# A change to a kernel

A Trainium2 kernel in Tile. Each change is traced through the code before it is run; then its result is given, and at the end why.

## The reference

~~~python
import jax, jax.numpy as jnp
from jax import lax
import numpy as np
D_MODEL = 1024
BATCH = 1
SEQ = 1024
DEPTH = 1
CHUNK = 64
HEAD_DIM = 64
RWKV_WIDTH = D_MODEL // 2
RWKV_HEADS = RWKV_WIDTH // HEAD_DIM
SC_WIDTH = D_MODEL // 4
SC_KERNEL = 3
CF_WIDTH = D_MODEL // 4
CF_KERNEL = 31
MIX_WIDTH = RWKV_WIDTH + SC_WIDTH + CF_WIDTH
IN_WIDTH = 3 * RWKV_WIDTH + 3 * SC_WIDTH + 2 * CF_WIDTH
DECAY_RANK = 64
ICLR_RANK = 64
GATE_RANK = 128
FFN_HIDDEN = ((8 * D_MODEL + 3 * 256 - 1) // (3 * 256)) * 256
NORM_EPS = 1e-6
LN_EPS = 1e-5
GN_EPS = 64e-5
kernel_name = "hymba_rwkv7_shortconv_conformer_trunk"
def rms_norm(x, g):
    x32 = x.astype(jnp.float32)
    y = x32 * lax.rsqrt(jnp.mean(x32 * x32, axis=-1, keepdims=True) + NORM_EPS)
    return (y * g.astype(jnp.float32)).astype(x.dtype)
def layer_norm(x, g, b):
    x32 = x.astype(jnp.float32)
    mu = jnp.mean(x32, axis=-1, keepdims=True)
    var = jnp.mean(jnp.square(x32 - mu), axis=-1, keepdims=True)
    y = (x32 - mu) * lax.rsqrt(var + LN_EPS)
    return (y * g.astype(jnp.float32) + b.astype(jnp.float32)).astype(x.dtype)
def token_shift(u):
    return jnp.pad(u[:, :-1], ((0, 0), (1, 0), (0, 0)))
def causal_dwconv(u, w):
    k_width, ch = w.shape
    return lax.conv_general_dilated(
        u, w[:, None, :].astype(u.dtype), window_strides=(1,), padding=[(k_width - 1, 0)],
        dimension_numbers=("NWC", "WIO", "NWC"), feature_group_count=ch)
def rwkv7_scan(r, w, k, v, a_vec, b_vec):
    xs = tuple(jnp.moveaxis(t, 1, 0) for t in (r, w, k, v, a_vec, b_vec))
    def step(S, inp):
        r_t, w_t, k_t, v_t, a_t, b_t = inp
        sa = jnp.einsum("bhij,bhj->bhi", S, a_t)
        S = S * w_t[:, :, None, :] + sa[..., None] * b_t[:, :, None, :] + v_t[..., None] * k_t[:, :, None, :]
        y = jnp.einsum("bhij,bhj->bhi", S, r_t)
        return S, y
    bsz, _, nh, nd = r.shape
    s0 = jnp.zeros((bsz, nh, nd, nd), jnp.float32)
    _, ys = lax.scan(step, s0, xs)
    return jnp.moveaxis(ys, 0, 1)
def rwkv7_group(h, rkv, mu_rkv, mu_wag, w0, w1, w2, a0, a1, a2, g1, g2, k_k, k_a, r_k, lnx_g, lnx_b):
    bsz, seq, _ = h.shape
    rkv = rkv + (token_shift(rkv) - rkv) * mu_rkv
    r, k, v = jnp.split(rkv, 3, axis=-1)
    dh = token_shift(h) - h
    xw = h + dh * mu_wag[0]
    xa = h + dh * mu_wag[1]
    xg = h + dh * mu_wag[2]
    w_log = -jax.nn.softplus(-(w0 + jnp.tanh(xw @ w1) @ w2).astype(jnp.float32)) - 0.5
    decay = jnp.exp(-jnp.exp(w_log))
    a = jax.nn.sigmoid((a0 + (xa @ a1) @ a2).astype(jnp.float32))
    g = jax.nn.sigmoid(xg @ g1) @ g2
    hs = lambda t: t.reshape(bsz, seq, RWKV_HEADS, HEAD_DIM)
    hp = lambda p: p.reshape(RWKV_HEADS, HEAD_DIM).astype(jnp.float32)
    r32, k32, v32 = (hs(t).astype(jnp.float32) for t in (r, k, v))
    a_h, w_h = hs(a), hs(decay)
    kk = k32 * hp(k_k)
    kk = kk / jnp.maximum(jnp.sqrt(jnp.sum(kk * kk, axis=-1, keepdims=True)), 1e-12)
    k32 = k32 * (1.0 + (a_h - 1.0) * hp(k_a))
    y = rwkv7_scan(r32, w_h, k32, v32, -kk, kk * a_h)
    mu = jnp.mean(y, axis=-1, keepdims=True)
    var = jnp.mean(jnp.square(y - mu), axis=-1, keepdims=True)
    y = (y - mu) * lax.rsqrt(var + GN_EPS)
    y = y * hp(lnx_g) + hp(lnx_b)
    bonus = jnp.sum(r32 * k32 * r_k.astype(jnp.float32), axis=-1, keepdims=True) * v32
    y = (y + bonus).reshape(bsz, seq, RWKV_WIDTH).astype(h.dtype)
    return y * g
def shortconv_group(sc_in, conv_w):
    gate_b, gate_c, u = jnp.split(sc_in, 3, axis=-1)
    return gate_b * causal_dwconv(gate_c * u, conv_w)
def conformer_group(cf_in, conv_w, conv_b, ln_g, ln_b):
    val, gate = jnp.split(cf_in, 2, axis=-1)
    u = val * jax.nn.sigmoid(gate)
    u = causal_dwconv(u, conv_w) + conv_b
    return jax.nn.silu(layer_norm(u, ln_g, ln_b))
def setup_inputs(seed: int = 0) -> dict:
    key = jax.random.key(seed)
    ks = iter(jax.random.split(key, 40))
    nrm = lambda shape, s: jax.random.normal(next(ks), shape, jnp.float32) * s
    unif = lambda shape: jax.random.uniform(next(ks), shape, jnp.float32)
    L = DEPTH
    return {
        "x": nrm((BATCH, SEQ, D_MODEL), 1.0),
        "w_in": nrm((L, D_MODEL, IN_WIDTH), D_MODEL ** -0.5),
        "mu_rkv": unif((L, 3 * RWKV_WIDTH)),
        "mu_wag": unif((L, 3, D_MODEL)),
        "w0": nrm((L, RWKV_WIDTH), 0.5),
        "w1": nrm((L, D_MODEL, DECAY_RANK), D_MODEL ** -0.5),
        "w2": nrm((L, DECAY_RANK, RWKV_WIDTH), 0.5 * DECAY_RANK ** -0.5),
        "a0": nrm((L, RWKV_WIDTH), 0.5),
        "a1": nrm((L, D_MODEL, ICLR_RANK), D_MODEL ** -0.5),
        "a2": nrm((L, ICLR_RANK, RWKV_WIDTH), 0.5 * ICLR_RANK ** -0.5),
        "g1": nrm((L, D_MODEL, GATE_RANK), D_MODEL ** -0.5),
        "g2": nrm((L, GATE_RANK, RWKV_WIDTH), GATE_RANK ** -0.5),
        "k_k": 0.85 + nrm((L, RWKV_WIDTH), 0.05),
        "k_a": 1.0 + nrm((L, RWKV_WIDTH), 0.05),
        "r_k": nrm((L, RWKV_HEADS, HEAD_DIM), 0.1),
        "lnx_g": 1.0 + nrm((L, RWKV_WIDTH), 0.05),
        "lnx_b": nrm((L, RWKV_WIDTH), 0.01),
        "sc_conv_w": nrm((L, SC_KERNEL, SC_WIDTH), SC_KERNEL ** -0.5),
        "cf_conv_w": nrm((L, CF_KERNEL, CF_WIDTH), CF_KERNEL ** -0.5),
        "cf_conv_b": nrm((L, CF_WIDTH), 0.01),
        "cf_ln_g": 1.0 + nrm((L, CF_WIDTH), 0.05),
        "cf_ln_b": nrm((L, CF_WIDTH), 0.01),
        "w_o": nrm((L, MIX_WIDTH, D_MODEL), MIX_WIDTH ** -0.5),
        "w_gate": nrm((L, D_MODEL, FFN_HIDDEN), D_MODEL ** -0.5),
        "w_up": nrm((L, D_MODEL, FFN_HIDDEN), D_MODEL ** -0.5),
        "w_down": nrm((L, FFN_HIDDEN, D_MODEL), FFN_HIDDEN ** -0.5),
        "pre_mix_g": 1.0 + nrm((L, D_MODEL), 0.05),
        "post_mix_g": 1.0 + nrm((L, D_MODEL), 0.05),
        "pre_ffn_g": 1.0 + nrm((L, D_MODEL), 0.05),
        "post_ffn_g": 1.0 + nrm((L, D_MODEL), 0.05),
    }
def reference(x, w_in, mu_rkv, mu_wag, w0, w1, w2, a0, a1, a2, g1, g2, k_k, k_a, r_k,
              lnx_g, lnx_b, sc_conv_w, cf_conv_w, cf_conv_b, cf_ln_g, cf_ln_b, w_o,
              w_gate, w_up, w_down, pre_mix_g, post_mix_g, pre_ffn_g, post_ffn_g):
    split_at = (3 * RWKV_WIDTH, 3 * RWKV_WIDTH + 3 * SC_WIDTH)
    for l in range(DEPTH):
        h = rms_norm(x, pre_mix_g[l])
        proj = h @ w_in[l]
        rkv, sc_in, cf_in = jnp.split(proj, split_at, axis=-1)
        y_rwkv = rwkv7_group(h, rkv, mu_rkv[l], mu_wag[l], w0[l], w1[l], w2[l], a0[l], a1[l], a2[l],
                             g1[l], g2[l], k_k[l], k_a[l], r_k[l], lnx_g[l], lnx_b[l])
        y_sc = shortconv_group(sc_in, sc_conv_w[l])
        y_cf = conformer_group(cf_in, cf_conv_w[l], cf_conv_b[l], cf_ln_g[l], cf_ln_b[l])
        mix = jnp.concatenate([y_rwkv, y_sc, y_cf], axis=-1) @ w_o[l]
        x = x + rms_norm(mix, post_mix_g[l])
        h2 = rms_norm(x, pre_ffn_g[l])
        f = (jax.nn.silu(h2 @ w_gate[l]) * (h2 @ w_up[l])) @ w_down[l]
        x = x + rms_norm(f, post_ffn_g[l])
    return x
_drawn_inputs = setup_inputs
def setup_inputs(seed=0):
    import zlib
    import numpy as np
    out = dict(_drawn_inputs(seed))
    spreads = {}
    factors = {'k_k': 64.0,
     'lnx_b': 21.553,
     'cf_conv_b': 7.924,
     'cf_ln_g': 2.705,
     'cf_ln_b': 22.234,
     'w1': 3.142,
     'w2': 3.128,
     'k_a': 3.255,
     'lnx_g': 4.107}
    for name, (base, spread) in spreads.items():
        noise = np.random.default_rng([zlib.crc32(name.encode()), seed]).standard_normal(out[name].shape)
        drawn = base * np.exp(spread * noise) if base else spread * noise
        out[name] = __import__('jax').numpy.asarray(drawn.astype(out[name].dtype))
    for name, factor in factors.items():
        out[name] = (out[name] * factor).astype(out[name].dtype)
    return out
~~~

## The kernel

This version passes the check below. Parts that the changes do not touch are left out, as marked.

~~~python
import math
from contextlib import ExitStack
import concourse.bass as bass
import concourse.tile as tile
from concourse import mybir
from concourse._compat import with_exitstack
F32 = mybir.dt.float32
F32R = mybir.dt.float32r
AF = mybir.ActivationFunctionType
ALU = mybir.AluOpType
AX = mybir.AxisListType
PSUM = bass.MemoryType.PSUM
DRAM = bass.MemoryType.DRAM
T = 1024
D = 1024
H = 512
NH = T // H
KT = D // 128
HID = 2816
NHID = HID // 128
KAP = math.exp(-0.5)
C_ID, C_TRI, C_BONES, C_CEN, C_LN = 0, 128, 256, 384, 512
C_MSTR, C_MINC, C_MOFF, C_I64, C_TT0, C_BIND, C_BM, C_MSEL = 640, 704, 768, 832, 896, 1152, 1154, 1156
C_N = 1158
FILL = 0.45
WB = 4
LOW = 0
V_MU, V_A0, V_KK, V_KA, V_RK, V_LG, V_LB = 0, 12, 16, 20, 24, 28, 32
V_SC, V_CFW, V_CFB, V_CFG, V_CFLB, V_PRE, V_PREF, V_WAG = 36, 42, 104, 106, 108, 110, 118, 126
V_N = 150
@with_exitstack
def tile_hymba_trunk(ctx, tc, x, w_in, vecs, w_l, w2a, a2, g2, w_o, w_gate, w_up, w_down,
                     gains, consts, out):
    nc = tc.nc
    te, ve, sc, gp, sy = nc.tensor, nc.vector, nc.scalar, nc.gpsimd, nc.sync
    cp = ctx.enter_context(tc.tile_pool(name="const", bufs=1))
    dr = ctx.enter_context(tc.tile_pool(name="scratch", bufs=1, space=DRAM))
    tp = ctx.enter_context(tc.tile_pool(name="acts", bufs=2))
    wp = ctx.enter_context(tc.tile_pool(name="weights", bufs=2))
    mp = ctx.enter_context(tc.tile_pool(name="work", bufs=1))
    sp = ctx.enter_context(tc.tile_pool(name="small", bufs=3))
    pA = ctx.enter_context(tc.tile_pool(name="pA", bufs=2, space=PSUM))
    pB = ctx.enter_context(tc.tile_pool(name="pB", bufs=4, space=PSUM))
    pS = ctx.enter_context(tc.tile_pool(name="pS", bufs=1, space=PSUM))
    cst = cp.tile([128, C_N], F32, name="cst")
    sy.dma_start(out=cst, in_=consts)
    vec = cp.tile([128, V_N], F32, name="vec")
    sy.dma_start(out=vec, in_=vecs)
    neg_half = cp.tile([128, 1], F32, name="neg_half")
    gp.memset(neg_half, -0.5)
    ident = cst[:, C_ID:C_ID + 128]
    def v1(col):
        return vec[:, col:col + 1]
    RING = {"e": 4, "ez": 4, "ld": 5, "am": 3, "AT": 1, "bv": 3, "sh": 2,  "RT": 3, "Vtok": 3, "Lo": 2, "Atok": 2,
            "Td": 1, "Nb": 1, "ZA": 4, "AKB": 2, "KB": 1, "Mg": 1, "yz": 1, "QM": 1, "Ac": 1, "Tc": 1, "tm": 1, "TT": 2}
    def wt(name, tag, shape, dtype=F32):
        return mp.tile(shape, dtype, name=name, tag=tag, bufs=RING[tag])
    ycat = dr.tile([D, T], F32, name="ycat")
    x1d = dr.tile([T, D], F32, name="x1d")
    mixd = [[[dr.tile([128, H], F32, name=f"mix{g}_{p}_{h}") for h in range(NH)] for p in range(4)] for g in range(5)]
    sgd = [dr.tile([H, 512], F32, name=f"sgd{h}") for h in range(NH)]
    def split(raw, hi, lo):
        sc.copy(hi, raw)
        ve.tensor_tensor(out=lo, in0=raw, in1=hi.bitcast(F32), op=ALU.subtract)
    def wsplit(raw, shape):
        hi = wp.tile(shape, F32R, name="whi", tag="whi", bufs=WB)
        lo = wp.tile(shape, F32R, name="wlo", tag="wlo", bufs=WB)
        split(raw, hi, lo)
        return hi, lo
    def weight(src):
        parts = []
        with tc.high_priority():
            for q in range(2):
                raw = wp.tile([128, 4, 128], F32, name="wraw", tag="wraw", bufs=3)
                sy.dma_start(out=raw, in_=src[:, 4 * q:4 * q + 4, :])
                parts.append(wsplit(raw, [128, 4, 128]))
        return parts
    def mm_unit(ps, w, act, stop=True):
        for k in range(KT):
            hi, lo = w[k // 4]
            mm3(ps, hi[:, k % 4, :], lo[:, k % 4, :], act[:, 0, k, :], act[:, 1, k, :], k == 0, stop and k == KT - 1)
            yield 0.65
    def mm3(ps, lhi, llo, rhi, rlo, start, stop):
        te.matmul(ps, lhsT=lhi, rhs=rhi, start=start, stop=False)
        te.matmul(ps, lhsT=lhi, rhs=rlo, start=False, stop=False)
        te.matmul(ps, lhsT=llo, rhs=rhi, start=False, stop=stop)
    def rsqrt_rows(pool, ssq, n, name):
        var = pool.tile([128, 1], F32, name=name + "v", tag="rsv")
        ve.tensor_scalar(out=var, in0=ssq, scalar1=1.0 / n, scalar2=1e-6, op0=ALU.mult, op1=ALU.add)
        rs = pool.tile([128, 1], F32, name=name + "r", tag="rsr")
        gp.tensor_tensor(out=rs, in0=var, in1=neg_half, op=ALU.pow)
        return rs
    def transpose_split(rows, gcol, hi, lo):
        for k in range(KT):
            pt = pB.tile([128, H], F32, name="pt", tag="b")
            for j in range(4):
                te.transpose(pt[:, j * 128:(j + 1) * 128], rows[j][:, k * 128:(k + 1) * 128], ident)
            sc.activation(hi[:, k, :], pt, AF.Copy, scale=v1(gcol + k))
            ve.scalar_tensor_tensor(out=lo[:, k, :], in0=pt, scalar=v1(gcol + k), in1=hi[:, k, :].bitcast(F32),
                                    op0=ALU.mult, op1=ALU.subtract)
    hT = []
    for h in range(NH):
        rows = []
        for j in range(4):
            t0 = h * H + j * 128
            xt = wt("xt", ("KB", "Mg", "QM")[(4 * h + j) % 3], [128, D])
            sy.dma_start(out=xt, in_=x[t0:t0 + 128, :])
            xs = wt("xs", "ZA" if h == 0 else ("AKB", "AKB", "yz", "QM")[j], [128, D])
            ssq = sp.tile([128, 1], F32, name="ssq", tag="ssq")
            sc.activation(xs, xt, AF.Square, accum_out=ssq)
# ... lines 111 to 113 left out
        hh = tp.tile([128, 2, KT, H], F32R, name="hT", tag="T")
        transpose_split(rows, V_PRE, hh[:, 0], hh[:, 1])
        hT.append(hh)
    def t2(name, tag="e", w=H):
        return wt(name, tag, [128, w])
    def yz(name, shape):
        return wt(name, "yz", shape)
    def pb(name):
        return pB.tile([128, H], F32, name=name, tag="b")
    omu = mp.tile([128, 12], F32, name="omu")
    ve.tensor_scalar(out=omu, in0=vec[:, V_MU:V_MU + 12], scalar1=-1.0, scalar2=1.0, op0=ALU.mult, op1=ALU.add)
    oka = mp.tile([128, 4], F32, name="oka")
    ve.tensor_scalar(out=oka, in0=vec[:, V_KA:V_KA + 4], scalar1=-1.0, scalar2=1.0, op0=ALU.mult, op1=ALU.add)
    def unit(w, h, name, box):
        ps = pA.tile([128, H], F32, name=name, tag="a")
        yield from mm_unit(ps, w, hT[h])
        box.append(ps)
    def shift_tile(name, prev, n, tag="sh"):
        t = t2(name, tag, H + n)
        if prev is None:
            gp.memset(t[:, 0:n], 0.0)
        else:
            gp.tensor_copy(out=t[:, 0:n], in_=prev[:, H:H + n])
        return t
    def row_rstd(sqs, rhs, nrhs, scale, eps, name, floor=False, tag="e"):
        pn = pS.tile([128, 4, nrhs], F32, name=name + "p", tag="s")
        for j in range(4):
            for q, sq in enumerate(sqs):
                te.matmul(pn[:, j, :], lhsT=sq[:, j * 128:(j + 1) * 128], rhs=rhs,
                          start=(q == 0), stop=(q == len(sqs) - 1))
        va = sp.tile([128, 4, nrhs], F32, name=name + "v", tag="va")
        if floor:
            ve.tensor_scalar(out=va, in0=pn, scalar1=eps, scalar2=None, op0=ALU.max)
        else:
            ve.tensor_scalar(out=va, in0=pn, scalar1=scale, scalar2=eps, op0=ALU.mult, op1=ALU.add)
        rs = sp.tile([128, 4, nrhs], F32, name=name + "r", tag="rs")
        gp.tensor_tensor(out=rs, in0=va, in1=neg_half.unsqueeze(2).to_broadcast([128, 4, nrhs]), op=ALU.pow)
        rx = t2(name + "x", tag)
        gp.tensor_copy(out=rx.rearrange("p (j q c) -> p j q c", j=4, q=nrhs),
                       in_=rs.unsqueeze(3).to_broadcast([128, 4, nrhs, 128 // nrhs]))
        return rx
    def bcast_rows(rx, name):
        pr = pb(name)
        for j in range(4):
            te.transpose(pr[:, j * 128:(j + 1) * 128], rx[:, j * 128:(j + 1) * 128], ident)
        return pr
    cfa = [[None, None], [None, None]]
    def cf_group(i):
        vals = []
        wv = weight(w_in[18 + i])
        for h in range(NH):
            box = []
            yield from unit(wv, h, "pv", box)
            t = t2("cfv", "am")
            sc.copy(t, box[0])
            vals.append(t)
        wg = weight(w_in[20 + i])
        u = None
        for h in range(NH):
# ... lines 173 to 177 left out
            u = mp.tile([128, H + 30], F32, name="cfu", tag=("ZA", "AKB")[i], bufs=RING[("ZA", "AKB")[i]])
# ... lines 179 to 184 left out
    def cf_taps(i, h, u):
        acc = t2("cfa", "ld")
        ve.tensor_scalar(out=acc, in0=u[:, 0:H], scalar1=v1(V_CFW + i * 31), scalar2=v1(V_CFB + i),
                         op0=ALU.mult, op1=ALU.add)
        for q in range(1, 31):
            ve.scalar_tensor_tensor(out=acc, in0=u[:, q:q + H], scalar=v1(V_CFW + i * 31 + q), in1=acc,
                                    op0=ALU.mult, op1=ALU.add)
            yield
        cfa[i][h] = acc
    taps = []
    def tap():
        while taps:
            if next(taps[0], 1) is None:
                return
            taps.pop(0)
    def cf_units():
        for i in range(2):
            yield from cf_group(i)
    def cf_norm(h):
        pm = pb("cfm")
        for i in range(2):
            te.matmul(pm, lhsT=cst[:, C_LN:C_LN + 128], rhs=cfa[i][h], start=(i == 0), stop=(i == 1))
        sqs = []
        for i in range(2):
# ... lines 209 to 212 left out
            sqs.append(sq)
        pr = bcast_rows(row_rstd(sqs, cst[:, C_LN:C_LN + 2], 2, 1.0, 1e-5, "cfr"), "cfb")
        for i in range(2):
            xc = cfa[i][h]
# ... lines 217 to 223 left out
    def lora():
        w2s = wt("w2s", "AT", [65, 512])
        sy.dma_start(out=w2s, in_=w2a)
        a2s = wt("a2s", "Td", [128, 512])
        sy.dma_start(out=a2s[64:128, :], in_=a2)
        g2s = wt("g2s", "Lo", [128, 512])
        sy.dma_start(out=g2s, in_=g2)
        for j in range(2):
            raw = wt("lraw", "yz", [128, KT, 128])
            sy.dma_start(out=raw, in_=w_l[j])
            wb = wt("lwb", "Mg", [128, KT, 128])
            wag = vec[:, V_WAG:V_WAG + 24].rearrange("p (m k) -> p m k", m=3)
            parts = [(0, 0, 64), (1, 64, 128)] if j == 0 else [(2, 0, 128)]
            for m, a, b in parts:
                gp.tensor_tensor(out=wb[:, :, a:b], in0=raw[:, :, a:b],
                                 in1=wag[:, m, :].unsqueeze(2).to_broadcast([128, KT, b - a]), op=ALU.mult)
            wa = raw
            gp.tensor_tensor(out=wa, in0=raw, in1=wb, op=ALU.subtract)
            sh = []
            for src in (wb, wa):
                ws = [wsplit(src[:, 4 * q:4 * q + 4, :], [128, 4, 128]) for q in range(2)]
                for h in range(NH):
                    box = []
                    yield from unit(ws, h, "pl", box)
                    if src is wb:
                        t = shift_tile("lsh", sh[0] if h else None, 1, "ez")
                        sc.copy(t[:, 1:H + 1], box[0])
                        sh.append(t)
                        continue
                    z = t2("lz", "am")
                    ve.tensor_tensor(out=z, in0=box[0], in1=sh[h][:, 0:H], op=ALU.add)
                    if j == 0:
                        zw = wt("zw", "am", [65, H])
                        gp.memset(zw[64:65, :], 1.0)
                        sc.activation(zw[0:64, :], z[0:64, :], AF.Tanh)
                        for q in range(4):
                            pw = pb("pw")
                            te.matmul(pw, lhsT=zw[:, q * 128:(q + 1) * 128], rhs=w2s, start=True, stop=True)
                            o = t2("sgo", "ez")
                            sc.activation(o, pw, AF.Sigmoid)
                            gp.dma_start(out=sgd[h][q * 128:(q + 1) * 128, :], in_=o)
                        for p in range(4):
                            pa_ = pb("pa_")
                            te.matmul(pa_, lhsT=a2s[64:128, p * 128:(p + 1) * 128], rhs=z[64:128, :],
                                      start=True, stop=True)
                            o = t2("ao", "ez")
                            sc.activation(o, pa_, AF.Sigmoid, bias=v1(V_A0 + p))
                            gp.dma_start(out=mixd[3][p][h], in_=o)
                    else:
                        sc.activation(z, z, AF.Sigmoid)
                        for p in range(4):
                            pg = pb("pg")
                            te.matmul(pg, lhsT=g2s[:, p * 128:(p + 1) * 128], rhs=z, start=True, stop=True)
                            o = t2("go", "ez")
                            sc.copy(o, pg)
                            gp.dma_start(out=mixd[4][p][h], in_=o)
    def rkv_units(p):
        for g in (1, 0, 2):
# ... lines 282 to 284 left out
            for h in range(NH):
# ... lines 286 to 288 left out
                prev = raw
                sc.copy(raw[:, 1:H + 1], box[0])
                t = t2("pm", "am")
                sc.activation(t, box[0], AF.Copy, scale=omu[:, col:col + 1])
                m = t2("m", "am")
                ve.scalar_tensor_tensor(out=m, in0=raw[:, 0:H], scalar=v1(V_MU + col), in1=t,
                                        op0=ALU.mult, op1=ALU.add)
                gp.dma_start(out=mixd[g][p][h], in_=m)
                yield 0.65
    def sc_units(i):
        cv = []
        w = weight(w_in[14 + i])
        for h in range(NH):
            box = []
            yield from unit(w, h, "psc", box)
            cc = t2("scc", "am")
            sc.copy(cc, box[0])
            cv.append(cc)
        w = weight(w_in[16 + i])
        u = None
        for h in range(NH):
# ... lines 310 to 316 left out
            for q in (1, 2):
                ve.scalar_tensor_tensor(out=acc, in0=u[:, q:q + H], scalar=v1(wc + q), in1=acc,
                                        op0=ALU.mult, op1=ALU.add)
        w = weight(w_in[12 + i])
        for h in range(NH):
# ... lines 322 to 325 left out
    state = {}
    hs = [slice(0, 64), slice(64, 128)]
    mstr = cst[:, C_MSTR:C_MSTR + 64].unsqueeze(1).unsqueeze(1).to_broadcast([128, 4, 2, 64])
    minc = cst[:, C_MINC:C_MINC + 64].unsqueeze(1).unsqueeze(1).to_broadcast([128, 4, 2, 64])
    def tt4(j):
        return slice(j * 128, (j + 1) * 128)
    def c64(t):
        return t.rearrange("p (c t) -> p c t", t=64)
    class Unit:
        def __init__(self, p, h):
            self.p, self.h = p, h
            self.pc = slice(p * 128, (p + 1) * 128)
        def ld(self, name, src, tag="ld"):
            t = t2(name, tag)
            sy.dma_start(out=t, in_=src)
            return t
        def s0(self):
            p, h = self.p, self.h
            self.sg = t2("sg", "ld")
            sy.dma_start(out=self.sg.rearrange("p (j c) -> p j c", j=4),
                         in_=sgd[h].rearrange("(j p) c -> p j c", p=128)[:, :, self.pc])
            self.k = self.ld("k", mixd[1][p][h])
            self.a = self.ld("a", mixd[3][p][h])
            self.r = self.ld("r", mixd[0][p][h])
            self.v = self.ld("v", mixd[2][p][h])
        def s1(self):
            p, h = self.p, self.h
            sg, k, a, r, v = self.sg, self.k, self.a, self.r, self.v
            RT = self.RT = t2("RT", "RT")
            pcu = pb("pcu")
            for j in range(4):
                te.matmul(pcu[:, tt4(j)], lhsT=sg[:, tt4(j)], rhs=cst[:, C_TRI:C_TRI + 128],
                          start=True, stop=True)
            sq = t2("sq")
            sc.activation(sq, k, AF.Square, scale=v1(V_KK + p))
            E = self.E = sp.tile([128, 8, 65], F32, name="E", tag="E", bufs=1)
            gp.memset(E[:, :, 0:1], 1.0)
            sc.activation(E[:, :, 1:65], pcu.rearrange("p (c t) -> p c t", t=64), AF.Exp, scale=-KAP)
            En = t2("En")
            sc.activation(En, pcu, AF.Exp, scale=KAP)
            yield 2.0
            rx = row_rstd([sq], cst[:, C_BIND:C_BIND + 2], 2, 1.0, 1e-24, "kn", floor=True)
            t1 = t2("t1")
            sc.activation(t1, a, AF.Identity, scale=v1(V_KA + p), bias=oka[:, p:p + 1])
            kp = t1
            gp.tensor_tensor(out=kp, in0=k, in1=t1, op=ALU.mult)
            ve.tensor_tensor(out=c64(RT), in0=c64(r), in1=E[:, :, 1:65], op=ALU.mult)
            yield 2.0
            KB = self.KB = wt("KB", "KB", [128, 2, H])
            ve.tensor_tensor(out=KB[:, 0, :], in0=kp, in1=En, op=ALU.mult)
            bn = t2("bn")
            ve.scalar_tensor_tensor(out=bn, in0=r, scalar=v1(V_RK + p), in1=kp, op0=ALU.mult, op1=ALU.mult)
            Pc = self.Pc = sp.tile([128, 8], F32, name="Pc", tag="Pc")
            gp.tensor_copy(out=Pc, in_=E[:, :, 64])
            yield 3.0
            prn = bcast_rows(rx, "prn")
            kk = t2("kk")
            ve.scalar_tensor_tensor(out=kk, in0=k, scalar=v1(V_KK + p), in1=prn, op0=ALU.mult, op1=ALU.mult)
            pbn = pb("pbn")
            te.matmul(pbn, lhsT=cst[:, C_BONES:C_BONES + 128], rhs=bn, start=True, stop=True)
            AT = self.AT = t2("AT", "AT")
            ve.scalar_tensor_tensor(out=c64(AT), in0=c64(kk), scalar=-1.0, in1=E[:, :, 0:64],
                                    op0=ALU.mult, op1=ALU.mult)
            gp.tensor_tensor(out=kk, in0=kk, in1=a, op=ALU.mult)
            ve.tensor_tensor(out=KB[:, 1, :], in0=kk, in1=En, op=ALU.mult)
            bv = self.bv = t2("bv", "bv")
            ve.tensor_tensor(out=bv, in0=pbn, in1=v, op=ALU.mult)
            Vtok = self.Vtok = wt("Vtok", "Vtok", [128, 4, 2, 64])
            pt = pb("ptv")
            for q in range(4):
                te.matmul(pt[:, tt4(q)], lhsT=v[:, tt4(q)], rhs=cst[:, C_CEN:C_CEN + 128], start=True, stop=True)
            sc.copy(Vtok.rearrange("p a b c -> p (a b c)"), pt)
            yield 1.0
        def s2(self):
            AT, KB, RT = self.AT, self.KB, self.RT
            AKB = self.AKB = wt("AKB", "AKB", [128, 2, 4, 2, 64])
            pss = [pb("pab"), pb("pab")]
            for c in range(8):
                for jh in range(2):
                    te.matmul(pss[jh][hs[c % 2], (c // 2) * 128:(c // 2 + 1) * 128],
                              lhsT=AT[hs[jh], c * 64:(c + 1) * 64],
                              rhs=KB[hs[jh], :, c * 64:(c + 1) * 64], start=True, stop=True)
            for jh in range(2):
                ve.tensor_tensor(out=AKB[:, jh], in0=pss[jh].rearrange("p (a b c) -> p a b c", a=4, b=2), in1=mstr,
                                 op=ALU.mult)
            yield 0
            Ac = wt("Ac", "Ac", [128, 8, 32])
            Ac2 = wt("Ac2", "Tc", [128, 8, 32])
            AB = AKB.rearrange("p j c q s -> p (j c) q s")[:, :, 1, :]
            ms = lambda b: cst[:, C_MSEL + b:C_MSEL + b + 1].unsqueeze(2).to_broadcast([128, 8, 32])
            gp.tensor_tensor(out=Ac, in0=AB[:, :, 0:32], in1=ms(0), op=ALU.mult)
            gp.tensor_tensor(out=Ac2, in0=AB[:, :, 32:64], in1=ms(1), op=ALU.mult)
            gp.tensor_tensor(out=Ac, in0=Ac, in1=Ac2, op=ALU.add)
            Mg = self.Mg = wt("Mg", "Mg", [128, 32, 32])
            ve.transpose(out=Mg.rearrange("p t s -> p s t"),
                         in_=Ac.rearrange("p n s -> p s n").unsqueeze(3).to_broadcast([128, 32, 8, 4]))
            gp.memset(Mg.rearrange("p t s -> p (t s)")[:, 0:1024:33], 1.0)
            TT = self.TT = wt("TT", "TT", [128, 8, 32])
            gp.tensor_copy(out=TT.rearrange("p a b -> p (a b)"), in_=cst[:, C_TT0:C_TT0 + 256])
            yield 0
            Lo = self.Lo = wt("Lo", "Lo", [128, 2, 4, 64])
            gp.tensor_tensor(out=Lo.rearrange("p j c s -> p (j c) s"), in0=AB,
                             in1=cst[:, C_MOFF:C_MOFF + 64].unsqueeze(1).to_broadcast([128, 8, 64]), op=ALU.mult)
            ZA = self.ZA = [wt("ZA", "ZA", [128, 4, 2, 128]) for _ in range(2)]
            pss = [pb("prb"), pb("prb")]
            for c in range(8):
                for z in range(2):
                    o = (c // 2) * 128 + z * 64
                    for jh in range(2):
                        te.matmul(pss[jh][hs[c % 2], o:o + 64], lhsT=KB[hs[jh], 1 - z, c * 64:(c + 1) * 64],
                                  rhs=RT[hs[jh], c * 64:(c + 1) * 64], start=True, stop=True)
            for jh in range(2):
                ve.tensor_tensor(out=ZA[jh][:, :, :, 0:64], in0=pss[jh].rearrange("p (a b c) -> p a b c", a=4, b=2),
                                 in1=minc, op=ALU.mult)
            yield 0
            Atok = self.Atok = wt("Atok", "Atok", [128, 4, 2, 64])
            pt = pb("pta")
            for q in range(4):
                te.transpose(pt[:, tt4(q)], AT[:, tt4(q)], ident)
            sc.copy(Atok.rearrange("p a b c -> p (a b c)"), pt)
            for z, src in ((0, 1), (1, 0)):
                pt = pb("ptz")
                for q in range(4):
                    te.transpose(pt[:, tt4(q)], KB[:, src, tt4(q)], ident)
                pv = pt.rearrange("p (a b c) -> p a b c", a=4, b=2)
                for jh in range(2):
                    sc.copy(ZA[jh][:, :, z, 64:128], pv[:, :, jh, :])
            yield 0
        def s3(self):
            Mg, TT = self.Mg, self.TT
            tm = wt("tm", "tm", [128, 8, 32])
            for t in range(1, 32):
                ni = t // 4 + 1
                ve.tensor_tensor(out=tm[:, 0:ni, 0:t + 1], in0=TT[:, 0:ni, 0:t + 1],
                                 in1=Mg[:, t, 0:t + 1].unsqueeze(1).to_broadcast([128, ni, t + 1]), op=ALU.mult)
                ve.tensor_reduce(out=TT[:, 0:ni, t:t + 1], in_=tm[:, 0:ni, 0:t + 1], axis=AX.X, op=ALU.add)
                if t % 2 == 0:
                    yield 1.0
            Tc = wt("Tc", "Tc", [128, 8, 32])
            ve.transpose(out=Tc.rearrange("p n (i q) -> p i n q", q=4), in_=TT.rearrange("p a b -> p (a b)"))
            Td = self.Td = wt("Td", "Td", [128, 2, 4, 64])
            gp.tensor_tensor(out=Td.rearrange("p j c (b s) -> p (j c) b s", b=2),
                             in0=Tc.unsqueeze(2).to_broadcast([128, 8, 2, 32]),
                             in1=cst[:, C_MSEL:C_MSEL + 2].unsqueeze(1).unsqueeze(3).to_broadcast([128, 8, 2, 32]),
                             op=ALU.mult)
            yield 3.0
        def apply(self, lhs, rhs, name):
            res = []
            for jh in range(2):
                ps = pb(name)
                for c in range(8):
                    te.matmul(ps[hs[c % 2], (c // 2) * 128:(c // 2 + 1) * 128],
                              lhsT=lhs(jh, c // 2, hs[c % 2]), rhs=rhs(jh, c // 2, hs[c % 2]),
                              start=True, stop=True)
                res.append(ps.rearrange("p (a b) -> p a b", a=4))
            return res
        def s4(self):
            Td, ZA, Lo, AKB, RT, Atok, Vtok = self.Td, self.ZA, self.Lo, self.AKB, self.RT, self.Atok, self.Vtok
            Y1 = yz("Y1", [128, 2, 4, 128])
            for jh, ps in enumerate(self.apply(lambda j, c, s: Td[s, j, c, :],
                                               lambda j, c, s: ZA[j][s, c, 0, :], "py1")):
                sc.copy(Y1[:, jh], ps)
            yield 1.3
            for jh, ps in enumerate(self.apply(lambda j, c, s: Lo[s, j, c, :],
                                               lambda j, c, s: Y1[s, j, c, :], "pz2")):
                ve.tensor_tensor(out=ZA[jh][:, :, 0, :], in0=ps, in1=ZA[jh][:, :, 0, :], op=ALU.add)
            yield 1.3
            Z = yz("Z", [128, 2, 4, 128])
            for jh, ps in enumerate(self.apply(lambda j, c, s: Td[s, j, c, :],
                                               lambda j, c, s: ZA[j][s, c, 0, :], "pz")):
                sc.copy(Z[:, jh], ps)
            yield 1.3
            for jh, ps in enumerate(self.apply(lambda j, c, s: AKB[s, j, c, 0, :],
                                               lambda j, c, s: Z[s, j, c, :], "ppk")):
                ve.tensor_tensor(out=ZA[jh][:, :, 1, :], in0=ps, in1=ZA[jh][:, :, 1, :], op=ALU.add)
            yield 0.6
            QM = self.QM = wt("QM", "QM", [128, 2, 4, 2, 64])
            i64 = cst[:, C_I64:C_I64 + 64].unsqueeze(1).to_broadcast([128, 4, 64])
            rt = RT.rearrange("p (a b c) -> p a b c", a=4, b=2)
            pss = [pb("pqm"), pb("pqm")]
            for q in range(4):
                for jh in range(2):
                    for c2 in range(2):
                        te.matmul(pss[c2][hs[jh], tt4(q)], lhsT=Atok[hs[c2], q, jh, :], rhs=Z[hs[c2], jh, q, :],
                                  start=True, stop=True)
            for c2 in range(2):
                pv = pss[c2].rearrange("p (a b c) -> p a b c", a=4, b=2)
                ve.tensor_tensor(out=QM[:, c2, :, 0, :], in0=pv[:, :, 0, :], in1=rt[:, :, c2, :], op=ALU.add)
                ve.tensor_tensor(out=QM[:, c2, :, 1, :], in0=pv[:, :, 1, :], in1=i64, op=ALU.add)
            yield 1.3
            yield 1.3
            Nb = self.Nb = wt("Nb", "Nb", [128, 4, 2, 64])
            Yb = self.Yb = t2("Yb", "ez")
            for c2 in range(2):
                ps = pb("pny")
                for q in range(4):
                    for jh in range(2):
                        te.matmul(ps[hs[jh], q * 64:(q + 1) * 64], lhsT=ZA[jh][hs[c2], q, 1, 64:128],
                                  rhs=Vtok[hs[c2], q, jh, :], start=True, stop=True)
                        te.matmul(ps[hs[jh], 256 + q * 64:256 + (q + 1) * 64], lhsT=Vtok[hs[c2], q, jh, :],
                                  rhs=ZA[jh][hs[c2], q, 1, 0:64], start=True, stop=True)
                sc.copy(Nb[:, :, c2, :], ps[:, 0:256].rearrange("p (a b) -> p a b", a=4))
                sc.copy(Yb.rearrange("p (a b c) -> p a b c", a=4, b=2)[:, :, c2, :],
                        ps[:, 256:512].rearrange("p (a b) -> p a b", a=4))
            yield 1.3
        def s6(self):
            p, h, QM, Pc, Nb = self.p, self.h, self.QM, self.Pc, self.Nb
            if h == 0:
                S = sp.tile([128, 64], F32, name="S", tag="S", bufs=2)
                gp.memset(S, 0.0)
            else:
                S = state[p]
            pya = pS.tile([128, H], F32, name="pya", tag="ya", bufs=1)
            for c in range(8):
                q = c // 2
                yc = slice(c * 64, (c + 1) * 64)
                ps = pS.tile([128, 64], F32, name="pst", tag="s", bufs=1)
                for jh in range(2):
                    te.matmul(ps[hs[jh], :], lhsT=cst[hs[jh], C_I64:C_I64 + 64], rhs=Nb[hs[jh], q, c % 2, :],
                              start=True, stop=False)
                for jh in range(2):
                    te.matmul(ps[hs[jh], :], lhsT=QM[hs[jh], c % 2, q, 1, :], rhs=S[hs[jh], :],
                              start=False, stop=True)
                Sn = sp.tile([128, 64], F32, name="S", tag="S", bufs=2)
                sc.activation(Sn, ps, AF.Copy, scale=Pc[:, c:c + 1])
                for jh in range(2):
                    te.matmul(pya[hs[jh], yc], lhsT=S[hs[jh], :], rhs=QM[hs[jh], c % 2, q, 0, :],
                              start=True, stop=True)
                S = Sn
                yield 0.65
            state[p] = S
            y = t2("y", "ez")
            ve.tensor_tensor(out=y, in0=pya, in1=self.Yb, op=ALU.add)
            g = self.ld("g", mixd[4][p][h], "ez")
            sq2 = t2("sq2", "ez")
            sc.activation(sq2, y, AF.Square)
            yield 1.3
            rx = row_rstd([sq2], cst[:, C_BIND:C_BIND + 2], 2, 1.0 / 64, 64e-5, "gn", tag="ez")
            yield 3.0
            prs = bcast_rows(rx, "prs")
            ve.tensor_tensor(out=y, in0=y, in1=prs, op=ALU.mult)
            ve.scalar_tensor_tensor(out=y, in0=y, scalar=v1(V_LG + p), in1=self.bv, op0=ALU.mult, op1=ALU.add)
            ve.scalar_tensor_tensor(out=y, in0=y, scalar=v1(V_LB + p), in1=g, op0=ALU.add, op1=ALU.mult)
            sy.dma_start(out=ycat[self.pc, h * H:(h + 1) * H], in_=y)
            yield 0
    def drain(g):
        for _ in g:
            pass
    done = [0]
    def filler_gen():
        for p in range(1, 4):
            yield from rkv_units(p)
            done[0] = p
        for i in range(2):
            yield from sc_units(i)
    def low(g):
        while True:
            with tc.high_priority(offset=-LOW):
                c = next(g, None)
            if c is None:
                return
            yield c
    filler = low(filler_gen())
    debt = [0.0]
    def fill(x):
        debt[0] += x * FILL
        while debt[0] > 0:
            c = next(filler, None)
            if c is None:
                debt[0] = 0.0
                return
            debt[0] -= c
    def need_rkv(p):
        while done[0] < p and next(filler, None) is not None:
            pass
    def weave(*gens):
        live = list(gens)
        while live:
            for g in list(live):
                c = next(g, None)
                if c is None:
                    live.remove(g)
                elif c:
                    fill(c)
    def drain_taps(g):
        for _ in g:
            tap()
# ... lines 613 to 622 left out
    def chain(*gens):
        for g in gens:
            yield from g
    drain(units[0].s2())
    for n, u in enumerate(units):
        gens = [u.s3()]
        if n:
# ... lines 630 to 638 left out
    gain = []
    for i, tag in ((0, "QM"), (1, "yz")):
        g = wt("gain", tag, [128, D])
        gp.dma_start(out=g, in_=gains[i:i + 1, :].to_broadcast([128, D]))
        gain.append(g)
    KORD = [4, 5, 6, 7, 0, 1, 2, 3]
    def load_y(h):
        yy = tp.tile([128, 2, KT, H], F32R, name="yT", tag="T")
        for k in KORD:
            raw = wp.tile([128, H], F32, name="wraw", tag="wraw", bufs=3)
            sy.dma_start(out=raw, in_=ycat[k * 128:(k + 1) * 128, h * H:(h + 1) * H])
            split(raw, yy[:, 0, k, :], yy[:, 1, k, :])
        return yy
    WO = ["ld"] * 5 + ["e"] * 4 + ["am"] * 3 + ["RT"] * 3 + ["bv"] * 3 + ["Vtok"] * 3 + ["Lo"] * 2 + ["AT"] + \
        ["Atok"] * 2 + ["ez"] * 4 + ["Td"] + ["sh"] * 2
    wo = {}
    def load_wo(dh):
        for k in KORD:
            raw = wp.tile([128, H], F32, name="wraw", tag="wraw", bufs=3)
            sy.dma_start(out=raw, in_=w_o[k * 128:(k + 1) * 128, dh * H:(dh + 1) * H])
            hi = wt("wohi", WO.pop(0), [128, H], F32R)
            lo = wt("wolo", WO.pop(0), [128, H], F32R)
            split(raw, hi, lo)
            wo[k, dh] = (hi, lo)
# ... lines 663 to 667 left out
    for h in range(NH):
        rows = []
        for j in range(4):
            t0 = h * H + j * 128
            pms = []
            x1 = wt("x1", "AKB", [128, D])
            ssq = sp.tile([128, 2], F32, name="ssm", tag="ssm")
            pp, tg = ((pA, "a"), (pB, "b"))[j % 2]
            for dh in range(2):
                pm = pp.tile([128, H], F32, name="pmx", tag=tg)
# ... lines 678 to 683 left out
            ss = sp.tile([128, 1], F32, name="ss1", tag="ss1")
            ve.tensor_tensor(out=ss, in0=ssq[:, 0:1], in1=ssq[:, 1:2], op=ALU.add)
            rs = rsqrt_rows(sp, ss, D, "mx")
            xt = wt("xt", ("KB", "Mg")[j % 2], [128, D])
            sy.dma_start(out=xt, in_=x[t0:t0 + 128, :])
            for dh in range(2):
                ds = slice(dh * H, (dh + 1) * H)
                ve.scalar_tensor_tensor(out=x1[:, ds], in0=pms[dh], scalar=rs, in1=gain[0][:, ds],
                                        op0=ALU.mult, op1=ALU.mult)
            gp.tensor_tensor(out=x1, in0=x1, in1=xt, op=ALU.add)
            sy.dma_start(out=x1d[t0:t0 + 128, :], in_=x1)
            xs = wt("xs", "ZA", [128, D])
            ss2 = sp.tile([128, 1], F32, name="ss2", tag="ss2")
            sc.activation(xs, x1, AF.Square, accum_out=ss2)
# ... lines 698 to 700 left out
        hh = tp.tile([128, 2, KT, H], F32R, name="h2T", tag="T")
        transpose_split(rows, V_PREF, hh[:, 0], hh[:, 1])
        hT2.append(hh)
    ACC = (["ld"] * 5 + ["e"] * 4 + ["ez"] * 4 + ["Lo"] * 2 + ["sh"])
# ... lines 705 to 708 left out
    FT = ["ZA"] * 4 + ["AKB"] * 2 + ["KB", "Mg"]
    XT = ["RT"] * 3 + ["Atok"] * 2 + ["Td", "AT"]
    DW = {"dhi": "bv", "dlo": "Vtok"}
    nf = 0
    for hb in range(NHID // 2):
        fs = []
        for j in range(2):
# ... lines 716 to 718 left out
            def gate(h):
                pg = pA.tile([128, H], F32, name="pg", tag="a")
                for _ in mm_unit(pg, wg, hT2[h]):
                    pass
                s = wt("s", "am", [128, H])
                sc.activation(s, pg, AF.Sigmoid)
                ve.tensor_tensor(out=s, in0=pg, in1=s, op=ALU.mult)
                ss.append(s)
            def up(h):
                s = ss[h]
                pu = pA.tile([128, H], F32, name="pu", tag="a")
                for _ in mm_unit(pu, wu, hT2[h]):
                    pass
                ve.tensor_tensor(out=s, in0=pu, in1=s, op=ALU.mult)
                f = wt("f", FT[len(fs) + 4 * (hb % 2)], [128, 2, H], F32R)
                split(s, f[:, 0, :], f[:, 1, :])
                fs.append(f)
# ... lines 736 to 743 left out
        for dh in range(2):
            for j in range(2):
                with tc.high_priority():
                    raw = wp.tile([128, H], F32, name="wraw", tag="wraw", bufs=3)
# ... lines 748 to 751 left out
                    else:
                        hi = wt("dhi", "bv", [128, H], F32R)
                        lo = wt("dlo", "Vtok", [128, H], F32R)
                        split(raw, hi, lo)
                        wd[j, dh] = (hi, lo)
        def down(i, dh):
            h, jj = i // 4, i % 4
            pd = pB.tile([128, H], F32, name="pd", tag="b")
            for j in range(2):
                f = fs[j * 2 + h]
                mm3(pd, f[:, 0, jj * 128:(jj + 1) * 128], f[:, 1, jj * 128:(jj + 1) * 128],
                    wd[j, dh][0], wd[j, dh][1], j == 0, j == 1)
            a = acc[i, dh]
            if hb == 0:
                sc.copy(a, pd)
            else:
                ve.tensor_tensor(out=a, in0=pd, in1=a, op=ALU.add)
        if not last:
            for dh in range(2):
                for i in range(8):
                    down(i, dh)
            continue
        for i in range(8):
            ssq = sp.tile([128, 2], F32, name="ssm", tag="ssm")
# ... lines 776 to 784 left out
            ss = sp.tile([128, 1], F32, name="ss1", tag="ss1")
            ve.tensor_tensor(out=ss, in0=ssq[:, 0:1], in1=ssq[:, 1:2], op=ALU.add)
            rs = rsqrt_rows(sp, ss, D, "fo")
            for dh in range(2):
                ds = slice(dh * H, (dh + 1) * H)
                a = acc[i, dh]
                ve.scalar_tensor_tensor(out=a, in0=a, scalar=rs, in1=gain[1][:, ds], op0=ALU.mult, op1=ALU.mult)
                (ve if i == 7 and dh else gp).tensor_tensor(out=a, in0=a, in1=xts[dh], op=ALU.add)
                sy.dma_start(out=out[i * 128:(i + 1) * 128, ds], in_=a)
def _constants(np):
# ... lines 795 to 805 left out
    c[:, C_MINC:C_MINC + 64] = q[:, None] <= s[None, :]
    c[:, C_MOFF:C_MOFF + 64] = (q[:, None] >= 32) & (s[None, :] < 32)
    c[:, C_I64:C_I64 + 64] = q[:, None] == s[None, :]
    i = np.arange(256)
# ... lines 810 to 813 left out
def kernel(**inputs):
# ... lines 815 to 820 left out
    def cols(a):
        a = np.asarray(a).reshape(-1, a.shape[-1] // 128, 128)
        return a.transpose(2, 0, 1).reshape(128, -1)
    def colblocks(w):
        n = w.shape[1] // 128
        return np.ascontiguousarray(w.reshape(KT, 128, n, 128).transpose(2, 1, 0, 3))
# ... lines 827 to 840 left out
    ]
    nc = _bacc.Bacc("TRN2", target_bir_lowering=False, num_devices=1)
    arrays, args = {}, []
    for name, a in feeds:
        a = np.ascontiguousarray(a)
        arrays[f"in_{name}"] = a
        args.append(nc.dram_tensor(f"in_{name}", a.shape, _mybir.dt.from_np(a.dtype), kind="ExternalInput").ap())
    args.append(nc.dram_tensor("out_0", (T, D), F32, kind="ExternalOutput").ap())
# ... lines 849 to 853 left out
~~~

## The check

Each version is built for the chip and then run in the instruction-level simulator with its race detector on. The run must end, and the outputs must be finite and agree with the reference within bounds. A version can fail by a data race, a semaphore race, a deadlock, NaN or inf, wrong values, a read of memory that it has not written, or a refusal by the build. The simulator fills memory that was never written with NaN and refuses most reads of bytes that still belong to an earlier tile. Tile gives a tile its slot at its first write; tiles of one tag take their slots in the order in which the code first writes them, while other ready work may be reordered; a deadlock over slots is found when the kernel is built.

## Change 1, to the kernel above

~~~diff
--- before.py
+++ after.py
@@ -423,9 +423,16 @@
             TT = self.TT = wt("TT", "TT", [128, 8, 32])
             gp.tensor_copy(out=TT.rearrange("p a b -> p (a b)"), in_=cst[:, C_TT0:C_TT0 + 256])
             yield 0
-            Lo = self.Lo = wt("Lo", "Lo", [128, 2, 4, 64])
-            gp.tensor_tensor(out=Lo.rearrange("p j c s -> p (j c) s"), in0=AB,
-                             in1=cst[:, C_MOFF:C_MOFF + 64].unsqueeze(1).to_broadcast([128, 8, 64]), op=ALU.mult)
+            LT = self.LT = wt("LT", "Lo", [128, 2, 4, 64])
+            gp.memset(LT[:, :, :, 0:32], 0.0)
+            pss = [pb("plt"), pb("plt")]
+            for c in range(8):
+                for jh in range(2):
+                    te.matmul(pss[jh][hs[c % 2], (c // 2) * 32:(c // 2 + 1) * 32],
+                              lhsT=KB[hs[jh], 1, c * 64:(c + 1) * 64],
+                              rhs=AT[hs[jh], c * 64 + 32:(c + 1) * 64], start=True, stop=True)
+            for jh in range(2):
+                sc.copy(LT[:, jh, :, 32:64], pss[jh][:, 0:128].rearrange("p (a b) -> p a b", a=4))
             ZA = self.ZA = [wt("ZA", "ZA", [128, 4, 2, 128]) for _ in range(2)]
             pss = [pb("prb"), pb("prb")]
             for c in range(8):
@@ -469,30 +476,36 @@
                              in1=cst[:, C_MSEL:C_MSEL + 2].unsqueeze(1).unsqueeze(3).to_broadcast([128, 8, 2, 32]),
                              op=ALU.mult)
             yield 3.0
-        def apply(self, lhs, rhs, name):
+        def apply(self, lhs, rhs, name, group=False):
             res = []
             for jh in range(2):
                 ps = pb(name)
                 for c in range(8):
                     te.matmul(ps[hs[c % 2], (c // 2) * 128:(c // 2 + 1) * 128],
                               lhsT=lhs(jh, c // 2, hs[c % 2]), rhs=rhs(jh, c // 2, hs[c % 2]),
-                              start=True, stop=True)
+                              start=not group or c < 2, stop=True, skip_group_check=group)
                 res.append(ps.rearrange("p (a b) -> p a b", a=4))
             return res
         def s4(self):
-            Td, ZA, Lo, AKB, RT, Atok, Vtok = self.Td, self.ZA, self.Lo, self.AKB, self.RT, self.Atok, self.Vtok
-            Y1 = yz("Y1", [128, 2, 4, 128])
-            for jh, ps in enumerate(self.apply(lambda j, c, s: Td[s, j, c, :],
-                                               lambda j, c, s: ZA[j][s, c, 0, :], "py1")):
-                sc.copy(Y1[:, jh], ps)
+            Td, ZA, LT, AKB, RT, Atok, Vtok = self.Td, self.ZA, self.LT, self.AKB, self.RT, self.Atok, self.Vtok
+            pss = [pb("plu"), pb("plu")]
+            for jh in range(2):
+                for c in range(8):
+                    te.matmul(pss[jh][hs[c % 2], (c // 2) * 32:(c // 2 + 1) * 32], lhsT=LT[hs[c % 2], jh, c // 2, :],
+                              rhs=Td[hs[c % 2], jh, c // 2, 0:32], start=True, stop=True)
+            for jh in range(2):
+                gp.memset(LT[:, jh, :, 32:64], 0.0)
+                sc.copy(LT[:, jh, :, 0:32], pss[jh][:, 0:128].rearrange("p (a b) -> p a b", a=4))
+            yield 0.6
+            Z = yz("Z", [128, 2, 4, 128])
+            res = self.apply(lambda j, c, s: Td[s, j, c, :], lambda j, c, s: ZA[j][s, c, 0, :], "pz", True)
+            for jh, ps in enumerate(res):
+                sc.copy(Z[:, jh], ps)
             yield 1.3
-            for jh, ps in enumerate(self.apply(lambda j, c, s: Lo[s, j, c, :],
-                                               lambda j, c, s: Y1[s, j, c, :], "pz2")):
-                ve.tensor_tensor(out=ZA[jh][:, :, 0, :], in0=ps, in1=ZA[jh][:, :, 0, :], op=ALU.add)
-            yield 1.3
-            Z = yz("Z", [128, 2, 4, 128])
-            for jh, ps in enumerate(self.apply(lambda j, c, s: Td[s, j, c, :],
-                                               lambda j, c, s: ZA[j][s, c, 0, :], "pz")):
+            for jh, ps in enumerate(res):
+                for c in range(8):
+                    te.matmul(ps[hs[c % 2], c // 2, :], lhsT=LT[hs[c % 2], jh, c // 2, :],
+                              rhs=Z[hs[c % 2], jh, c // 2, :], start=False, stop=True, skip_group_check=True)
                 sc.copy(Z[:, jh], ps)
             yield 1.3
             for jh, ps in enumerate(self.apply(lambda j, c, s: AKB[s, j, c, 0, :],
~~~

### Trace

1. Hunks in order.
   - s2: `Lo` (SBUF, tag "Lo", 2 slots, gp multiply by C_MOFF) is replaced by `LT` in the same tag and shape. It is filled by a gp memset of columns 0:32 and by scalar copies of 16 matmuls from two new pB tiles "plt" into columns 32:64.
   - `apply`: gains `group`, which alters `start` and passes `skip_group_check`.
   - s4: `Y1` is gone. Two pB tiles "plu" are formed from LT and Td, and LT is rewritten from them. "pz" is computed once, copied to Z, accumulated into again with start=False, and copied to Z again. The DVE update of `ZA[jh][:, :, 0, :]` is gone.

2. Algebra. The old code gives Y1 = Td'·ZA, ZA' = ZA + Lo'·Y1 and Z = Td'·ZA' (prime = transpose, since lhsT enters transposed). So Z = Y1 + Td'Lo'Y1 = Y1 + (Lo·Td)'Y1. The new second pass must therefore use lhsT = Lo·Td, with rows t and columns s'.

3. Does "plt" hold Lo transposed? `lhsT=KB[hs[jh], 1, c * 64:(c + 1) * 64]` and `rhs=AT[hs[jh], c * 64 + 32:(c + 1) * 64]` give out[s, t-32] = sum over channels of KB1[s]·AT[t]. The old pab has AT as lhsT and KB as rhs, with plane 1 giving AB[t, s]: the same product transposed. Copied to columns 32:64, it gives LT[s, t] = AB[t, s] for t≥32. For s<32, t>s always holds, so a strict lower mask would change nothing there.

4. For s≥32 nothing is masked. Do these rows leak? They meet `rhs=Td[hs[c % 2], jh, c // 2, 0:32]`. Td block b is Tc times C_MSEL+b. The lines in `_constants` that set C_MSEL are left out, but Ac uses `ms(0)` on AB columns 0:32 and `ms(1)` on 32:64 to pick diagonal blocks. Column 0 is thus zero on rows ≥32 of each chunk, and each such row is multiplied by 0. Could it be inf times 0? Within rows 32..63 the exponent gap is at most 31 steps of KAP≈0.6065 times a sigmoid below 1, so about e^19. En alone stays under e^(0.6065·64)≈e^39. Both are finite in fp32, so nothing leaks.

5. The plu product: out[t, s'] = sum_s LT[s,t]·Td[s,s'] = (Lo·Td)[t,s'] for t≥32. For t<32 the columns `LT[:, :, :, 0:32]` are 0.0, so those rows are 0. It is then placed in `LT[:, jh, :, 0:32]`, with 32:64 cleared. As lhsT, column s'<32 receives the correction and s'≥32 receives 0. That matches step 2.

6. Coverage of the small PSUM tiles. c=0: partitions 0:64, columns 0:32. c=1: 64:128, 0:32. c=5: 64:128, 64:96. c=7: 64:128, 96:128. The copies read `[:, 0:128]` on all 128 partitions, and all of it is written. As (p, a=4, b=32), index a is c//2, which agrees with LT's third dimension. LT is complete before plu reads it: 0:32 from the memset and 32:64 from two copies covering jh 0 and 1.

7. Operands. Each new matmul is fp32 with SBUF inputs and both operands on the same 64 partitions. Its output starts at partition 0 or 64 and lies within one bank (at most 512 columns). GpSimd touches only LT in SBUF, while ScalarE reads PSUM. In plt, jh selects the row tile and also the bank, so two row tiles never share a bank. In plu and both pz passes, the row tile is hs[c%2] and the output is hs[c%2] too, so row tiles sharing a bank keep to disjoint quadrants. The Trainium skill's PSUM page reports its two-row-tile collision within one bank and quadrant; the TensorE guide quoted there is stricter, by bank. The original `apply` already issued exactly this partition pattern in its py1, pz2 and pz calls, and start or stop does not alter it.

8. Written bits, first pass. For one jh, c=0 has start=True: bits of the bank in quadrants 0 and 1 clear, then columns 0:128 are set. c=1 does so for quadrants 2 and 3 without touching 0 and 1. c=2 has start=False on columns 128:256 with clear bits, so it overwrites and sets. c=7 does the same at columns 384:512, partitions 64:128. Every column ends overwritten and set. The Trainium skill's PSUM page names this idiom: `first_mm` only on the first matmul there, with disjoint columns.

9. Could c=2 be issued before c=0, and then have its bits cleared? Its sources are Td (one gp op), ZA columns 0:64 (one DVE op over all chunks) and ZA columns 64:128 (one scalar copy over all chunks). All eight become ready together, and priority follows program order. The tracker for same-bank accesses also gives two TensorE instructions queue order, and matmuls complete in program order. The order holds.

10. Second pass. `ps[hs[c % 2], c // 2, :]` indexes the rearranged [128, 4, 128] view: c=0 → columns 0:128, c=5 → 256:384 on partitions 64:128, c=7 → 384:512. The same elements as in pass one are hit, all with bits set, so each adds. The intermediate `sc.copy(Z[:, jh], ps)` neither sets nor clears bits, and the page allows a synchronised mid-group read. Between them no start=True reaches this bank, because the tile owns it.

11. Ordering around Z. The matmuls for jh read Z[:, jh], and the following copy overwrites Z[:, jh]; that is a write after read on one tile, tracked. The first copy's read of ps precedes the start=False writes, likewise tracked. LT's rewrite follows all 16 plu matmuls in the code, and `gp.memset` and `sc.copy` touch disjoint columns. The second-pass matmuls read LT after both.

12. PSUM slots: pB has 4, and two pz tiles now stay live across `yield 1.3`. Can the woven generators starve? Their printed segments hold at most two pB tiles at a time (pab, prb, plt pairs; pcu, prn, pbn and ptv released within their own segment), and unit work and fillers use pA. In s2, prb after plt needs the plt copies, which depend on KB, AT and a free "Lo" slot for LT. The pz release needs Z, LT and plu, all first written earlier in code. No dependence runs from pz's release to a later pB tile. cf_norm is partly left out; its printed part shows pm and one bcast tile, two at most.

13. SBUF slots. "Lo" keeps 2 slots, with its last read still in s4, before the ppk stage that reads AKB. "yz" (1 slot) now carries only Z instead of Y1 then Z. KB and AT get one extra reader ahead of their existing later readers in s2 (prb, ptz, pta). No slot order reverses.

14. Removed update: is ZA plane 0 read after pz? ppk writes plane 1 from plane 1, and pny reads plane 1 only. Nothing wants the updated plane 0. The removed `self.Lo` has no remaining printed reader.

15. Precision: Lo·Td is formed in fp32 from the same factors and the rest is only reassociated, so the difference is rounding. `low-precision` types are not involved.

16. Weighing. The riskiest new access is the start=False accumulation into pz after a read and with starts only at c<2. It is closed by `start=not group or c < 2` per quadrant pair together with full column coverage in pass one. The transposed product and the unmasked rows close through Td's zero block. The remaining doubt lies in slot pressure on pB and the handling of `skip_group_check`. The forecast is that the check is met.

Verdict before the run: it passes the check (chance of passing: 87 in 100).

### Result

The version passed the check.

## Why change 1 passed

A near version gave wrong values:

~~~text
output 0 (1, 1024, 1024): relative error 9.636e-02 (under 2e-2 is asked for); farthest at (0, 691, 18): 0.7868156433105469 for 2.339024543762207
~~~

From that version to this one:

~~~diff
--- before.py
+++ after.py
@@ -477,5 +477,5 @@
                              op=ALU.mult)
             yield 3.0
-        def apply(self, lhs, rhs, name):
+        def apply(self, lhs, rhs, name, group=False):
             res = []
             for jh in range(2):
@@ -484,5 +484,5 @@
                     te.matmul(ps[hs[c % 2], (c // 2) * 128:(c // 2 + 1) * 128],
                               lhsT=lhs(jh, c // 2, hs[c % 2]), rhs=rhs(jh, c // 2, hs[c % 2]),
-                              start=True, stop=True)
+                              start=not group or c < 2, stop=True, skip_group_check=group)
                 res.append(ps.rearrange("p (a b) -> p a b", a=4))
             return res
@@ -499,5 +499,5 @@
             yield 0.6
             Z = yz("Z", [128, 2, 4, 128])
-            res = self.apply(lambda j, c, s: Td[s, j, c, :], lambda j, c, s: ZA[j][s, c, 0, :], "pz")
+            res = self.apply(lambda j, c, s: Td[s, j, c, :], lambda j, c, s: ZA[j][s, c, 0, :], "pz", True)
             for jh, ps in enumerate(res):
                 sc.copy(Z[:, jh], ps)
~~~

The weakest place is the second pass of "pz", which adds with `start=False` into banks the first pass filled. `start=not group or c < 2` keeps it right: with `group` True, only c=0 and c=1 clear bits, one for each half of the partitions. Chunks c=2 to 7 find clear bits, overwrite and set them, so all 512 columns are set when the second pass adds.

The rule is from the Trainium skill's PSUM page: a `first_mm` matmul clears written bits over the whole 2 KiB bank in the quadrants it writes, leaving data. The near version calls `apply` without `True`, so all eight matmuls start a group. After c=6 and c=7 only columns 384:512 keep their bits. The second pass then overwrites columns 0:384, leaving the (Lo·Td) correction alone in place of Y1 plus correction for six of eight chunks. That is finite and wrong, as the relative error of 9.636e-02 shows. The farthest element, row 691, lies in the second half at c=2, an overwritten chunk, though the carried state also spreads the error, so this match is likely, not proof.

The algebra holds: Z = Y1 + (Lo·Td)'Y1, and the unmasked rows s≥32 meet the zero block of `Td[..., 0:32]`.

The trace in hindsight. The forecast was right; steps 8 and 10 decided it.

Step 4: "at most 31 steps" is false: E is shifted by one, so s=63, t=32 gives 32 steps, about e^19.4, still finite.

Step 12: "at most two pB tiles at a time" holds in code order, where each pair's last read comes before the next pair's first write. One s2 segment still makes four in turn (the plt and prb pairs), and s1's last makes three (prn, pbn, ptv), so more than two may be live when ready work is reordered.

Step 13: "now carries only Z" is false: `lraw`, some `xs` and `gain` use "yz" too.

Step 4 inferred C_MSEL, and step 12 leaned on partly unseen cf_norm. Step 9's order between starts was partly a guess about scheduling. The result settles, for this build and simulator, slot pressure, `skip_group_check` and that order; the chip was not run.

To carry over. When a change adds a later start=False pass into a PSUM bank filled by several matmuls, check that only the first matmul in each bank and quadrant starts the group, and that the first pass sets every column added to later.
